# First mixer (RG-LRU): paired weight splitting, engine moves for decay, gating and small loads

A Trainium2 kernel in Tile, reviewed for correctness before it was run.

## The reference

~~~python
import math
import jax, jax.numpy as jnp
from jax import lax
import numpy as np
D_MODEL = 1024
BATCH = 1
SEQ = 256
DEPTH = 2
GRID_W = 64
CTX_LEN = 256
N_MIXERS = 2
N_MOD = 6
NORM_EPS = 1e-6
POS_BASE = 10000.0
RNN_WIDTH = 1280
RNN_HEADS = 5
RNN_BLOCK = RNN_WIDTH // RNN_HEADS
CONV_WIDTH = 4
CONV_PAD_LEFT = 2
CONV_PAD_RIGHT = CONV_WIDTH - 1 - CONV_PAD_LEFT
LRU_C = 8.0
LAMBDA_MIN = 0.9
LAMBDA_MAX = 0.999
SGU_WIDTH = 2048
SGU_HEADS = 8
SGU_GROUP = SGU_WIDTH // SGU_HEADS
CHUNK = 128
N_EXPERTS = 64
TOP_K = 8
N_GROUPS = 8
TOPK_GROUPS = 4
EXPERTS_PER_GROUP = N_EXPERTS // N_GROUPS
EXPERT_FF = 256
SHARED_FF = 256
ROUTED_SCALE = 2.5
MOE_BLOCK = 128
kernel_name = 'hybrid_rglru_sgu_moe_dit'
def rmsnorm(x, g):
    x32 = x.astype(jnp.float32)
    y = x32 * lax.rsqrt(jnp.mean(x32 * x32, axis=-1, keepdims=True) + NORM_EPS)
    return (y * g.astype(jnp.float32)).astype(x.dtype)
def layernorm(x, g, b):
    x32 = x.astype(jnp.float32)
    mu = jnp.mean(x32, axis=-1, keepdims=True)
    xc = x32 - mu
    y = xc * lax.rsqrt(jnp.mean(xc * xc, axis=-1, keepdims=True) + NORM_EPS)
    return (y * g.astype(jnp.float32) + b.astype(jnp.float32)).astype(x.dtype)
def sincos_2d(rows, d):
    quarter = d // 4
    omega = 1.0 / (POS_BASE ** (jnp.arange(quarter, dtype=jnp.float32) / quarter))
    def emb(n):
        p = jnp.arange(n, dtype=jnp.float32)[:, None] * omega[None, :]
        return jnp.concatenate([jnp.sin(p), jnp.cos(p)], axis=-1)
    er, ec = emb(rows), emb(GRID_W)
    pe = jnp.concatenate([jnp.broadcast_to(er[:, None, :], (rows, GRID_W, d // 2)),
                          jnp.broadcast_to(ec[None, :, :], (rows, GRID_W, d // 2))], axis=-1)
    return pe.reshape(rows * GRID_W, d)
def dwconv_centred(u, w, b):
    t = u.shape[1]
    up = jnp.pad(u, ((0, 0), (CONV_PAD_LEFT, CONV_PAD_RIGHT), (0, 0)))
    return sum(up[:, k:k + t] * w[k] for k in range(CONV_WIDTH)) + b
def lru_coeffs(u, r_w, r_b, i_w, i_b, lam, reset_first):
    u = u.astype(jnp.float32)
    ub = u.reshape(u.shape[:2] + (RNN_HEADS, RNN_BLOCK))
    r = jax.nn.sigmoid(jnp.einsum('bthi,hij->bthj', ub, r_w.astype(jnp.float32)).reshape(u.shape) + r_b.astype(jnp.float32))
    ig = jax.nn.sigmoid(jnp.einsum('bthi,hij->bthj', ub, i_w.astype(jnp.float32)).reshape(u.shape) + i_b.astype(jnp.float32))
    log_a = LRU_C * r * jax.nn.log_sigmoid(lam.astype(jnp.float32))
    a = jnp.exp(log_a)
    mult = jnp.sqrt(-jnp.expm1(2.0 * log_a))
    if reset_first:
        mult = mult.at[:, 0].set(1.0)
    return a, mult * ig * u
def linear_scan(a, b):
    def combine(l, r):
        return l[0] * r[0], r[0] * l[1] + r[1]
    _, h = lax.associative_scan(combine, (a, b), axis=1)
    return h
def rglru_mixer(hx, hc, w_in, conv_w, conv_b, r_w, r_b, i_w, i_b, lam, w_out, ctx_out):
    gate_x, ux = jnp.split(hx @ w_in, 2, axis=-1)
    ux = dwconv_centred(ux, conv_w, conv_b)
    uc = dwconv_centred(hc @ w_in[:, RNN_WIDTH:], conv_w, conv_b)
    yx = 0.0
    yc = 0.0
    for d in range(2):
        flip = (lambda t: jnp.flip(t, axis=1)) if d == 1 else (lambda t: t)
        a_c, b_c = lru_coeffs(flip(uc), r_w[d], r_b[d], i_w[d], i_b[d], lam[d], True)
        h_c = linear_scan(a_c, b_c)
        a_x, b_x = lru_coeffs(flip(ux), r_w[d], r_b[d], i_w[d], i_b[d], lam[d], False)
        b_x = b_x.at[:, 0].add(a_x[:, 0] * h_c[:, -1])
        yx = yx + flip(linear_scan(a_x, b_x))
        if ctx_out:
            yc = yc + flip(h_c)
    out_x = (jax.nn.gelu(gate_x) * yx.astype(hx.dtype)) @ w_out
    if not ctx_out:
        return out_x, None
    gate_c = hc @ w_in[:, :RNN_WIDTH]
    out_c = (jax.nn.gelu(gate_c) * yc.astype(hc.dtype)) @ w_out
    return out_x, out_c
def sgu_mixer(h, w_in, ln_g, ln_b, w_s, b_s, w_out):
    bsz, t, _ = h.shape
    u, v = jnp.split(jax.nn.gelu(h @ w_in), 2, axis=-1)
    v = layernorm(v, ln_g, ln_b)
    vc = v.reshape(bsz, t // CHUNK, CHUNK, SGU_HEADS, SGU_GROUP)
    sv = jnp.einsum('gpq,bnqgd->bnpgd', w_s, vc) + b_s.T[:, :, None]
    return (u * sv.reshape(bsz, t, SGU_WIDTH)) @ w_out
def swiglu(x, w_gu, w_down):
    g, u = jnp.split(x @ w_gu, 2, axis=-1)
    return (jax.nn.silu(g) * u) @ w_down
def moe_ffn(xn, router_w, router_b, w_gu, w_down, ws_gu, ws_down):
    n_tok, d = xn.shape
    scores = jax.nn.sigmoid(jnp.dot(xn.astype(jnp.float32), router_w.astype(jnp.float32)))
    sel = scores + router_b.astype(jnp.float32)
    grp_score = lax.top_k(sel.reshape(n_tok, N_GROUPS, EXPERTS_PER_GROUP), 2)[0].sum(-1)
    _, top_grp = lax.top_k(grp_score, TOPK_GROUPS)
    grp_keep = jnp.any(top_grp[:, :, None] == jnp.arange(N_GROUPS)[None, None, :], axis=1)
    keep = jnp.repeat(grp_keep, EXPERTS_PER_GROUP, axis=1)
    _, eidx = lax.top_k(jnp.where(keep, sel, -jnp.inf), TOP_K)
    gate = jnp.take_along_axis(scores, eidx, axis=1)
    gate = (gate / jnp.sum(gate, axis=-1, keepdims=True) * ROUTED_SCALE).astype(xn.dtype)
    n_assign = n_tok * TOP_K
    n_blocks = (n_assign + N_EXPERTS * (MOE_BLOCK - 1) + MOE_BLOCK - 1) // MOE_BLOCK
    n_pad = n_blocks * MOE_BLOCK
    flat_e = eidx.reshape(-1)
    flat_tok = jnp.repeat(jnp.arange(n_tok, dtype=jnp.int32), TOP_K)
    order = jnp.argsort(flat_e)
    se, stok, sw = flat_e[order], flat_tok[order], gate.reshape(-1)[order]
    counts = jax.ops.segment_sum(jnp.ones_like(flat_e), flat_e, num_segments=N_EXPERTS)
    padded = (counts + MOE_BLOCK - 1) // MOE_BLOCK * MOE_BLOCK
    pad_end = jnp.cumsum(padded)
    pad_start = pad_end - padded
    start = jnp.cumsum(counts) - counts
    dest = pad_start[se] + jnp.arange(n_assign, dtype=se.dtype) - start[se]
    buf_tok = jnp.full((n_pad,), n_tok, jnp.int32).at[dest].set(stok)
    buf_w = jnp.zeros((n_pad,), xn.dtype).at[dest].set(sw)
    block_e = jnp.minimum(jnp.searchsorted(pad_end, jnp.arange(n_blocks, dtype=pad_end.dtype) * MOE_BLOCK, side='right'), N_EXPERTS - 1)
    x_pad = jnp.concatenate([xn, jnp.zeros((1, d), xn.dtype)], axis=0)
    def expert_block(args):
        tok, w, e = args
        return swiglu(x_pad[tok], w_gu[e], w_down[e]) * w[:, None]
    y = lax.map(expert_block, (buf_tok.reshape(n_blocks, MOE_BLOCK), buf_w.reshape(n_blocks, MOE_BLOCK), block_e))
    routed = jax.ops.segment_sum(y.reshape(n_pad, d), buf_tok, num_segments=n_tok + 1)[:n_tok]
    return routed + swiglu(xn, ws_gu, ws_down)
def setup_inputs(seed: int = 0) -> dict:
    key = jax.random.key(seed)
    ks = iter(jax.random.split(key, 40))
    def nrm(shape, scale):
        return jax.random.normal(next(ks), shape, jnp.float32) * scale
    d = D_MODEL
    n_a = (DEPTH + N_MIXERS - 1) // N_MIXERS
    n_b = DEPTH // N_MIXERS
    lam_u = jax.random.uniform(next(ks), (n_a, 2, RNN_WIDTH), jnp.float32, LAMBDA_MIN, LAMBDA_MAX)
    return {
        'x': nrm((BATCH, SEQ, d), 1.0),
        'c': nrm((BATCH, d), 1.0),
        'ctx': nrm((BATCH, CTX_LEN, d), 1.0),
        'c_ctx': nrm((d,), 1.0),
        'ada_w': nrm((DEPTH, d, N_MOD * d), 0.5 * d ** -0.5),
        'ada_b': nrm((DEPTH, N_MOD * d), 0.02),
        'mix_norm_g': 1.0 + nrm((DEPTH, d), 0.02),
        'ffn_norm_g': 1.0 + nrm((DEPTH, d), 0.02),
        'a_w_in': nrm((n_a, d, 2 * RNN_WIDTH), d ** -0.5),
        'a_conv_w': nrm((n_a, CONV_WIDTH, RNN_WIDTH), CONV_WIDTH ** -0.5),
        'a_conv_b': nrm((n_a, RNN_WIDTH), 0.02),
        'a_gate_r_w': nrm((n_a, 2, RNN_HEADS, RNN_BLOCK, RNN_BLOCK), RNN_BLOCK ** -0.5),
        'a_gate_r_b': nrm((n_a, 2, RNN_WIDTH), 0.02),
        'a_gate_i_w': nrm((n_a, 2, RNN_HEADS, RNN_BLOCK, RNN_BLOCK), RNN_BLOCK ** -0.5),
        'a_gate_i_b': nrm((n_a, 2, RNN_WIDTH), 0.02),
        'a_lambda': jnp.log(lam_u) - jnp.log1p(-lam_u),
        'a_w_out': nrm((n_a, RNN_WIDTH, d), RNN_WIDTH ** -0.5),
        'b_w_in': nrm((n_b, d, 2 * SGU_WIDTH), d ** -0.5),
        'b_ln_g': 1.0 + nrm((n_b, SGU_WIDTH), 0.02),
        'b_ln_b': nrm((n_b, SGU_WIDTH), 0.02),
        'b_w_s': nrm((n_b, SGU_HEADS, CHUNK, CHUNK), CHUNK ** -0.5),
        'b_b_s': 1.0 + nrm((n_b, SGU_HEADS, CHUNK), 0.02),
        'b_w_out': nrm((n_b, SGU_WIDTH, d), SGU_WIDTH ** -0.5),
        'router_w': nrm((DEPTH, d, N_EXPERTS), d ** -0.5),
        'router_b': nrm((DEPTH, N_EXPERTS), 0.01),
        'moe_w_gu': nrm((DEPTH, N_EXPERTS, d, 2 * EXPERT_FF), d ** -0.5),
        'moe_w_down': nrm((DEPTH, N_EXPERTS, EXPERT_FF, d), EXPERT_FF ** -0.5),
        'shared_w_gu': nrm((DEPTH, d, 2 * SHARED_FF), d ** -0.5),
        'shared_w_down': nrm((DEPTH, SHARED_FF, d), SHARED_FF ** -0.5),
        'final_norm_g': 1.0 + nrm((d,), 0.02),
    }
def reference(x, c, ctx, c_ctx, ada_w, ada_b, mix_norm_g, ffn_norm_g,
              a_w_in, a_conv_w, a_conv_b, a_gate_r_w, a_gate_r_b, a_gate_i_w, a_gate_i_b, a_lambda, a_w_out,
              b_w_in, b_ln_g, b_ln_b, b_w_s, b_b_s, b_w_out,
              router_w, router_b, moe_w_gu, moe_w_down, shared_w_gu, shared_w_down, final_norm_g):
    bsz, s, d = x.shape
    rows = s // GRID_W
    x = x + sincos_2d(rows, d).astype(x.dtype)[None]
    cx = ctx
    silu_c = jax.nn.silu(c)
    silu_cc = jax.nn.silu(c_ctx)
    for i in range(DEPTH):
        kind, j = i % N_MIXERS, i // N_MIXERS
        ctx_live = any(l % N_MIXERS == 0 for l in range(i + 1, DEPTH))
        mod = silu_c @ ada_w[i] + ada_b[i]
        mod_c = silu_cc @ ada_w[i] + ada_b[i]
        sh1, sc1, g1, sh2, sc2, g2 = jnp.split(mod[:, None, :], N_MOD, axis=-1)
        csh1, csc1, cg1, csh2, csc2, cg2 = jnp.split(mod_c, N_MOD)
        hx = rmsnorm(x, mix_norm_g[i]) * (1.0 + sc1) + sh1
        if kind == 0:
            hc = rmsnorm(cx, mix_norm_g[i]) * (1.0 + csc1) + csh1
            yx, yc = rglru_mixer(hx, hc, a_w_in[j], a_conv_w[j], a_conv_b[j], a_gate_r_w[j], a_gate_r_b[j],
                                 a_gate_i_w[j], a_gate_i_b[j], a_lambda[j], a_w_out[j], ctx_live)
        else:
            yx = sgu_mixer(hx, b_w_in[j], b_ln_g[j], b_ln_b[j], b_w_s[j], b_b_s[j], b_w_out[j])
            if ctx_live:
                hc = rmsnorm(cx, mix_norm_g[i]) * (1.0 + csc1) + csh1
                yc = sgu_mixer(hc, b_w_in[j], b_ln_g[j], b_ln_b[j], b_w_s[j], b_b_s[j], b_w_out[j])
        x = x + g1 * yx
        if ctx_live:
            cx = cx + cg1 * yc
        hx = rmsnorm(x, ffn_norm_g[i]) * (1.0 + sc2) + sh2
        if ctx_live:
            hc = rmsnorm(cx, ffn_norm_g[i]) * (1.0 + csc2) + csh2
            n_c = hc.shape[0] * hc.shape[1]
            out = moe_ffn(jnp.concatenate([hc.reshape(-1, d), hx.reshape(-1, d)], axis=0), router_w[i], router_b[i],
                          moe_w_gu[i], moe_w_down[i], shared_w_gu[i], shared_w_down[i])
            cx = cx + cg2 * out[:n_c].reshape(cx.shape)
            x = x + g2 * out[n_c:].reshape(x.shape)
        else:
            out = moe_ffn(hx.reshape(-1, d), router_w[i], router_b[i], moe_w_gu[i], moe_w_down[i],
                          shared_w_gu[i], shared_w_down[i])
            x = x + g2 * out.reshape(x.shape)
    return rmsnorm(x, final_norm_g)
_first_inputs = setup_inputs
def setup_inputs(seed=0):
    import zlib
    import numpy as np
    out = dict(_first_inputs(seed))
    spreads = {}
    factors = {'a_gate_r_b': 14.739,
     'a_gate_i_b': 3.845,
     'b_ln_g': 23.699,
     'b_ln_b': 23.482,
     'b_b_s': 22.95,
     'final_norm_g': 8.488}
    for name, (base, spread) in spreads.items():
        noise = np.random.default_rng([zlib.crc32(name.encode()), seed]).standard_normal(out[name].shape)
        drawn = base * np.exp(spread * noise) if base else spread * noise
        out[name] = __import__('jax').numpy.asarray(drawn.astype(out[name].dtype))
    for name, factor in factors.items():
        out[name] = (out[name] * factor).astype(out[name].dtype)
    return out
_narrow_inputs = setup_inputs
def setup_inputs(seed=0):
    out = dict(_narrow_inputs(seed))
    wider = {'b_ln_g': 4.54, 'b_ln_b': 4.49, 'b_b_s': 4.46, 'final_norm_g': 3.19}
    for name, times in wider.items():
        mean = out[name].mean()
        out[name] = (mean + times * (out[name] - mean)).astype(out[name].dtype)
    return out
_drawn_inputs = setup_inputs
def setup_inputs(seed=0):
    import zlib
    import numpy as np
    out = dict(_drawn_inputs(seed))
    spreads = {}
    factors = {}
    for name, (base, spread) in spreads.items():
        noise = np.random.default_rng([zlib.crc32(name.encode()), seed]).standard_normal(out[name].shape)
        drawn = base * np.exp(spread * noise) if base else spread * noise
        out[name] = __import__('jax').numpy.asarray(drawn.astype(out[name].dtype))
    for name, factor in factors.items():
        out[name] = (out[name] * factor).astype(out[name].dtype)
    return out
~~~

## The kernel before

This version passed the check below.

Parts that the change does not touch are left out, as marked.

~~~python
from collections import deque
from contextlib import ExitStack
import numpy as np
import concourse.bass as bass
import concourse.tile as tile
from concourse import mybir
from concourse.bass import ds
F32 = mybir.dt.float32
F32R = mybir.dt.float32r
BF = mybir.dt.bfloat16
I32 = mybir.dt.int32
AF = mybir.ActivationFunctionType
OP = mybir.AluOpType
P = 128
D = 1024
KD = 8
T = 256
E = 64
EPS = 1e-6
RING = 8
NEXT = (0, 2, 2)
STATS_AT = 2
LN_AT = [(0, 3), (0, 7), (1, 6), (2, 3)]
ROWS_AT = [(1, 2), (1, 6)]
GATE_AT = [(1, 6), (2, 2), (2, 7), (3, 5)]
SPLIT_AT = (3, 5)
SPLIT = 3
FILL = [(1, 0, 1), (3, 2, 1), (2, 2, 1), (2, 2, 1), (1, 2, 4)]
LATE_FILL = sum(map(sum, FILL)) - 24
NAT = 2
TOP = 5
UNITS = [0] * TOP + [4] * 3 + [3] * 3 + [2] * 16 + [1] * 35 + [0] * NAT
KINDS = {"c": (4, 1, 1, 1, 1), "d": (3, 1, 2, 1, 1), "e": (2, 2, 2, 1, 1), "g": (2, 2, 1, 1, 1, 1)}
BATCHES = "cedgecdgecd"
TOP_AT = {1: 0, 3: 1, 5: 2, 7: 3, 9: 4}
# ... lines 36 to 70 left out
RK, GROUPS = make_plan()
NG = len(GROUPS)
# ... lines 73 to 91 left out
BATCH_TILES = batch_tiles()
COLS = {}
# ... lines 94 to 118 left out
CONSTS = make_consts()
# ... lines 120 to 178 left out
LOAD, LATE = 2.6, -0.3
COST = dict(step=1.46, down2=2.95, half=3.6, side=0.6, scatter=4.0, flip=0.25, gather=2.0, down=3.6)
READY = 5.0
class Stream:
# ... lines 183 to 197 left out
    def pump(self):
        while len(self.tiles) < len(self.loads) and self.slots:
# ... lines 200 to 203 left out
            t = w[0].tile([P, 2048], F32, name=w[1])
# ... lines 205 to 223 left out
def build(nc, tc, a):
    es = ExitStack()
    with es:
        pp = es.enter_context(tc.tile_pool(name="pp", bufs=1))
        rp = es.enter_context(tc.tile_pool(name="rp", bufs=1))
        ps = es.enter_context(tc.tile_pool(name="ps", bufs=6, space=bass.MemoryType.PSUM))
        ps1 = es.enter_context(tc.tile_pool(name="ps1", bufs=2, space=bass.MemoryType.PSUM))
        dr = es.enter_context(tc.tile_pool(name="dr", bufs=1, space=bass.MemoryType.DRAM))
        es.enter_context(tc.manual_schedule())
        _body(nc, tc, a, pp, rp, ps, ps1, dr)
def _body(nc, tc, a, pp, rp, ps, ps1, dr):
    V, S, G, PE = nc.vector, nc.scalar, nc.gpsimd, nc.tensor
    st = Stream(nc)
    def mm(out, lhsT, rhs, start, stop):
        PE.matmul(out, lhsT, rhs, start=start, stop=stop, skip_group_check=True)
    def mm3(out, wh, wl, xh, xl, start, stop):
        mm(out, wh, xh, start, False)
        mm(out, wh, xl, False, False)
        mm(out, wl, xh, False, stop)
    def bank(shape=(P, 512)):
        return ps.tile(list(shape), F32, name="b")
    def bcast_row(src, n, off=0):
        return bass.AP(tensor=src.tensor, offset=src.offset + off, ap=[[0, P], [1, n]])
    def w(name, ap, need=None, parts=None):
        def fn(t):
            if parts is None:
# ... lines 250 to 272 left out
    for kind, i in plan0[1:]:
# ... lines 274 to 279 left out
        elif kind == "O":
            w("a_out", a["a_o1"][i])
        elif kind == "Q":
            w("a_out", a["a_o2"])
        elif kind == "F":
            l, c, k = fillers[i]
            w("ada", a["ada_w"][l, c, k])
    orders = {}
    def moe_loads(l):
        tiles = [x for b in BATCH_TILES for x in b]
        for i, (part, q) in enumerate(tiles):
            halves = [slice(0, 1024), slice(1024, 2048)] if i >= len(tiles) - SPLIT else [slice(0, 2048)]
            def fn(t, q=q, part=part, l=l, halves=halves):
                if part == 0:
                    orders[l, q] = nc.sync.value_load(orders[l][0:1, q:q + 1], min_val=64 * l, max_val=64 * l + 63)
                e = orders[l, q]
                if part < 2:
# ... lines 297 to 300 left out
                for h in halves:
                    nc.sync.dma_start(t[:, h], src[:, h])
            st.add(f"m{part}", fn, ("order", l))
    def ffn_loads(l):
# ... lines 305 to 329 left out
    cst = pp.tile([P, CONSTS.shape[1]], F32, name="cst")
    ccs = pp.tile([P, 2, 8], F32, name="ccs")
    S.dma_start(ccs[:, 0, :], a["c"])
    S.dma_start(ccs[:, 1, :], a["cc"])
    xT = pp.tile([P, 8, T], F32, name="xT")
    def small(name, shape, src):
        t = pp.tile([P] + shape, F32, name=name)
        S.dma_start(t, src)
        return t
    C = {k: cst[:, o:o + n] for k, (o, n) in COLS.items()}
    ident = C["ident"]
    adab = pp.tile([P, 2, 6, 8], F32, name="adab")
    mixg = pp.tile([P, 2, 8], F32, name="mixg")
    onesf = pp.tile([P, P], F32, name="onesf")
    V.memset(onesf, 1.0)
    onesb = pp.tile([P, P], BF, name="onesb")
    V.memset(onesb, 1.0)
    warm_t = pp.tile([P, 1], F32, name="warm_t")
    stat = pp.tile([P, 8, 32], F32, name="stat")
    V.memset(stat, 0.0)
    for v in range(2):
        S.activation(out=stat[:, :, v], in_=ccs[:, v, :], func=AF.Silu)
    mod = pp.tile([P, 2, 6, 8], F32, name="mod")
    modc = pp.tile([P, 2, 8], F32, name="modc")
    identb = pp.tile([P, P], BF, name="identb")
    ltrib = pp.tile([P, P], BF, name="ltrib")
    rs_d = pp.tile([P, 2, P], F32, name="rs_d")
    later = {}
    def late_small():
# ... lines 359 to 361 left out
        later["s2"] = pp.tile([P, 8], F32, name="s2")
        later["rb"] = pp.tile([P, 2, 64], F32, name="rb")
        S.dma_start(later["rb"].rearrange("p l e -> p (l e)"), bcast_row(a["r_b"], 128))
    def warm(func):
        S.activation(out=warm_t, in_=onesf[:, 0:1], func=func)
    ada_ps = {}
    def ada_mm(n, k, p):
        t = st.tile(n)
# ... lines 370 to 372 left out
    def ada_done(l, c, p, tmp, name, bufs):
        r = tmp.tile([P, 512], F32, name=name, bufs=bufs)
# ... lines 375 to 378 left out
    def ada_half(n, i, p):
        t = st.tile(n)
# ... lines 381 to 384 left out
    def ada_quarter(n, i, p):
        t = st.tile(n)
# ... lines 387 to 390 left out
    def ada_quarter_done(b, p, tmp):
        r = tmp.tile([P, 512], F32, name="hf", bufs=4)[:, :P]
# ... lines 393 to 397 left out
    def ada_half_done(v, p, tmp, name, bufs):
        r = tmp.tile([P, 512], F32, name=name, bufs=bufs)[:, :256]
        V.transpose(out=r, in_=p[:, :256])
        V.tensor_tensor(out=mod[:, 1, v, :], in0=r.rearrange("p (b r) -> p b r", b=8)[:, :, 0], in1=adab[:, 1, v, :], op=OP.add)
    def ada_step(l, c, k, tmp):
        if k == 0:
            ada_ps[l, c] = bank() if (l, c) == (1, 1) else ps1.tile([P, 512], F32, name="s")
        ada_mm(st.reserve("ada"), k, ada_ps[l, c])
        if k == 7:
            ada_done(l, c, ada_ps[l, c], tmp, "hf", 4)
    def scale_of(out, sc, g):
        V.scalar_tensor_tensor(out=out, in0=sc, scalar=1.0, in1=g, op0=OP.add, op1=OP.mult)
    def rsqrt(m, n):
        y = pp.tile([P, n], F32, name=f"rq_y{n}")
        q = pp.tile([P, n], F32, name=f"rq_q{n}")
        h = pp.tile([P, n], F32, name=f"rq_h{n}")
# ... lines 414 to 423 left out
    def root(m, y, n):
        q = pp.tile([P, n], F32, name=f"rq_r{n}")
        V.reciprocal(out=q, in_=m)
        S.activation(out=y, in_=q, func=AF.Sqrt)
        V.scalar_tensor_tensor(out=m, in0=m, scalar=-0.5, in1=y, op0=OP.mult, op1=OP.mult)
        V.tensor_tensor(out=m, in0=m, in1=y, op=OP.mult)
        V.scalar_tensor_tensor(out=y, in0=m, scalar=1.5, in1=y, op0=OP.add, op1=OP.mult)
    def rstd_of(p, n, out, dg=None):
        m = pp.tile([P, n], F32, name=f"rs_m{n}")
        V.tensor_scalar(out=m, in0=p, scalar1=1.0 / D, scalar2=EPS, op0=OP.mult, op1=OP.add)
        y = pp.tile([P, n], F32, name=f"rq_y{n}")
        root(m, y, n)
        dg = rs_d if dg is None else dg
        nd = dg.shape[1]
        def spread():
            for i in range(n):
                V.tensor_scalar(out=dg[:, i % nd, :], in0=ident, scalar1=y[:, i:i + 1], scalar2=None, op0=OP.mult)
                mm(out[:, i * P:(i + 1) * P], onesf, dg[:, i % nd, :], i == 0, True)
        return y, spread
    def splitter(tmp, tiles, eng, bufs=4):
        out = []
        def get(q, last=None):
            while len(out) < min(q + 3, last or 4 * len(tiles)):
                i, c = divmod(len(out), 4)
                t = st.tile(tiles[i])[:, 512 * c:512 * c + 512]
                hi = tmp.tile([P, 512], F32R, name="wh", bufs=bufs)
                lo = tmp.tile([P, 512], F32R, name="wl", bufs=bufs)
                S.copy(out=hi, in_=t)
                eng(i, c).tensor_tensor(out=lo, in0=t, in1=hi.bitcast(F32), op=OP.subtract)
                out.append((hi, lo))
                if c == 3:
                    st.free(tiles[i])
            return out[max(q, 0)]
        return get
    def cut(parts, c):
        return [x[:, c * P:c * P + P] for x in parts]
    class Tail:
        def __init__(self, tmp, l, gain, rw, name, bufs, per=2, some=6):
            self.per, self.some = per, some
            self.tmp, self.l, self.gain, self.router = tmp, l, gain, rw is not None
            self.name, self.bufs = name, bufs
            self.csh = rs_d[:, 1, 0:64]
            self.p = ps1.tile([P, 512], F32, name="s")
# ... lines 467 to 471 left out
            if rw is not None:
                s2 = later["s2"]
                self.rws = rws = tmp.tile([P, 8, 64], F32, name="rws", bufs=1)
# ... lines 475 to 487 left out
        def square(self, dt):
            n = self.per
            if dt % n == 0:
                self.q = self.tmp.tile([P, n, T], F32, name=self.name, bufs=self.bufs)
            q = self.q[:, dt % n, :]
            S.activation(out=q, in_=xT[:, dt, :], func=AF.Square)
            if dt == 0:
                self.acc = q
            elif dt < self.some:
                G.tensor_tensor(out=self.acc, in0=self.acc, in1=q, op=OP.add)
            self.pend.append((dt, q))
        def flush(self):
            if self.router:
# ... lines 501 to 503 left out
            for k, q in self.pend:
# ... lines 505 to 508 left out
                for tt in range(2):
                    self._mm(self.ss[:, tt:tt + 1], q[:, tt * P:(tt + 1) * P], onesf[:, 0:1], k == 7)
            self.pend = []
    def mixer0(rx):
      with tc.tile_pool(name="m0", bufs=1) as mp, tc.tile_pool(name="m0t", bufs=2) as tp:
        h0t = [rx.tile([P, 4, 512], F32R, name=f"wx{i}") for i in range(4)]
        def h0(x, k):
            return h0t[2 * x + k // 4][:, k % 4, :]
        zh = mp.tile([P, 10, T], F32R, name="zh")
        zl = mp.tile([P, 10, T], F32R, name="zl")
        ys, gs = {}, {}
        rw = mp.tile([P, 8, 64], F32, name="rw")
        cw = mp.tile([P, 4, 10], F32, name="cw")
        cb = mp.tile([P, 10], F32, name="cb")
        rb_ = mp.tile([P, 2, 10], F32, name="rb_")
        ib_ = mp.tile([P, 2, 10], F32, name="ib_")
        lam = mp.tile([P, 2, 10], F32, name="lam")
        pe = tp.tile([P, 272], F32, name="T", bufs=2)
        cx = [tp.tile([P, 4, T], F32, name="I", bufs=2) for _ in range(2)]
        nc.sync.dma_start(pe, a["pe"])
        for k in (0, 4):
            nc.sync.dma_start(xT[:, k:k + 4], a["x"][:, k:k + 4])
        for k in (0, 4):
            nc.sync.dma_start(cx[k // 4], a["ctx"][:, k:k + 4])
        nc.sync.dma_start(cst[:, :P], a["cst"][:, :P])
        nc.sync.dma_start(adab, a["ada_b"])
        nc.sync.dma_start(mixg, a["mix_g"])
        st.grow(rp, "wr", RING)
        for t_, n_ in ((cw, "a_cw"), (cb, "a_cb"), (rb_, "a_rb"), (ib_, "a_ib"), (lam, "a_lam")):
            S.dma_start(t_, a[n_])
        for half, e in ((0, pe[:, :16].rearrange("p (k r) -> p k r", k=4).unsqueeze(3).to_broadcast([P, 4, 4, 64])),
                        (1, pe[:, 16:].rearrange("p (k c) -> p k c", k=4).unsqueeze(2).to_broadcast([P, 4, 4, 64]))):
            xv = xT[:, 4 * half:4 * half + 4, :].rearrange("p k (r c) -> p k r c", r=4)
            V.tensor_tensor(out=xv, in0=xv, in1=e, op=OP.add)
        p = bank()
        qx = tp.tile([P, 8, T], F32, name="us", bufs=1)
        qc = [tp.tile([P, 4, T], F32, name="uc", bufs=2) for _ in range(2)]
        for half in range(2):
            q = [qc[k // 4] if half else qx[:, k:k + 4] for k in (0, 4)]
            for k in (0, 4):
                S.activation(out=q[k // 4], in_=cx[k // 4] if half else xT[:, k:k + 4, :], func=AF.Square)
            V.tensor_tensor(out=q[0], in0=q[0], in1=q[1], op=OP.add)
            q = q[0]
            V.tensor_tensor(out=q[:, :2], in0=q[:, :2], in1=q[:, 2:], op=OP.add)
            for i in range(2):
                for tt in range(2):
                    mm(p[:, 2 * half + tt:2 * half + tt + 1], q[:, i, tt * P:(tt + 1) * P], onesf[:, 0:1], half + i + tt == 0, i == 1)
        warm(AF.Sqrt)
        rsb = bank()
        _, spread = rstd_of(p[:, 0:4], 4, rsb, tp.tile([P, 4, P], F32, name="hf", bufs=4))
        xn = [tp.tile([P, 4, T], F32, name="Tt", bufs=2) for _ in range(2)]
# ... lines 560 to 563 left out
        nz = mp.tile([P, 2, 10], F32, name="nz")
        nz2 = mp.tile([P, 2, 10], F32, name="nz2")
        s0 = mp.tile([P, 2, 10], F32, name="s0")
        s1 = mp.tile([P, 2, 10], F32, name="s1")
        s2 = mp.tile([P, 2, 10], F32, name="s2")
        sx = mp.tile([P, 8], F32, name="sx")
        sc = mp.tile([P, 8], F32, name="sc")
        users = [i for i, e in enumerate(plan0) if e[0] != "F"]
        def split_eng(i, c):
            kind, j = plan0[users[i]]
            return G if kind in "AC" and j == 0 or kind == "O" else V
        base = 8
        wq = splitter(tp, [2] + [base + i for i in users[1:]], split_eng, 7)
        def ready(n):
            wq(n - 3)
        def decay():
            S.activation(out=s0, in_=lam, func=AF.Abs)
            S.activation(out=s0, in_=s0, func=AF.Exp, scale=-1.0)
            G.tensor_scalar(out=s1, in0=s0, scalar1=2.0, scalar2=None, op0=OP.add)
            V.reciprocal(out=s1, in_=s1)
# ... lines 584 to 595 left out
        def first_quarter(b):
# ... lines 597 to 607 left out
            for k in ks:
                for half, src, s_, b_ in ((0, xn, sx, mod[:, 0, 0, :]), (1, cx, sc, modc[:, 0, :])):
                    S.activation(out=h0(0, k)[:, half * T:(half + 1) * T], in_=src[k], func=AF.Identity,
                                 scale=s_[:, k:k + 1], bias=b_[:, k:k + 1])
                if k == 0:
                    wq(-2)
            for k in ks:
                f = tp.tile([P, 2, T], F32, name="hf", bufs=4)
# ... lines 616 to 618 left out
        def h_low(k, f):
            V.tensor_tensor(out=h0(1, k), in0=f.rearrange("p s t -> p (s t)"),
                                                   in1=h0(0, k).bitcast(F32), op=OP.subtract)
        ucs = {}
        def A(h, q):
            uc = tp.tile([P, 2, 2, T], F32, name="uc", bufs=2)
            us = tp.tile([P, 2, 2, 512], F32R, name="us", bufs=1)
            ucs[h] = uc, us
            def conv(i, p):
                ft = 2 * h + i
                pv = p.rearrange("p (s t) -> p s t", s=2)
                o = uc[:, i]
                S.activation(out=o, in_=pv, func=AF.Identity, scale=cw[:, 2, ft:ft + 1], bias=cb[:, ft:ft + 1])
                for kk, (d0, d1, s0_, s1_) in ((0, (2, T, 0, T - 2)), (1, (1, T, 0, T - 1)), (3, (0, T - 1, 1, T))):
                    V.scalar_tensor_tensor(out=o[:, :, d0:d1], in0=pv[:, :, s0_:s1_], scalar=cw[:, kk, ft:ft + 1],
                                           in1=o[:, :, d0:d1], op0=OP.mult, op1=OP.add)
                of = o.rearrange("p s t -> p (s t)")
                V.tensor_copy(out=us[:, 0, i, :], in_=of)
                V.tensor_tensor(out=us[:, 1, i, :], in0=of, in1=us[:, 0, i, :].bitcast(F32), op=OP.subtract)
            ps_ = [bank(), bank()]
            steps = [(i, k) for k in range(8) for i in range(2)] if h == 0 else [(i, k) for i in range(2) for k in range(8)]
            for i, k in steps:
                if h == 0 and i == 0 and k:
                    yield
                wc = divmod(2 * k + i if h == 0 else 8 * i + k, 4)
                mm3(ps_[i], *cut(wq(q + wc[0], 4 if h == 0 and k < 7 else None), wc[1]), h0(0, k), h0(1, k), k == 0, k == 7)
                if k == 7:
                    ready(q + 8)
                    conv(i, ps_[i])
            ready(q + 11)
            roots()
        held, rooted, done = deque(), deque(), []
        first_quarter(0)
        assert st.reserve("a_in") == 2
        a0 = A(0, 0)
        for b in range(1, 4):
            for _ in range(NEXT[b - 1]):
                next(a0)
            normalise(range(2 * b, 2 * b + 2))
            first_quarter(b)
            if b == 1:
                wq(1, 4)
                decay()
        for t_ in (rb_, ib_):
            G.tensor_scalar(out=t_, in0=t_, scalar1=0.5, scalar2=None, op0=OP.mult)
        def B(h, q):
            warm(AF.Exp)
            uc, us = ucs.pop(h)
            y = ys[h] = tp.tile([P, 2, T], F32, name="hf", bufs=4)
            for jt in range(2):
                ft = 2 * h + jt
                ta, te, ti = (tp.tile([P, 2, 512], F32, name=n, bufs=2) for n in ("T", "Tt", "I"))
                pg = [bank() for _ in range(4)] if jt == 0 else [None] * 4
                def part(g, d, k):
                    mm3(pg[2 * g + d], *cut(wq(q + 2 * jt + g), 2 * d + k), us[:, 0, k, :], us[:, 1, k, :], k == 0, k == 1)
                if jt == 0:
                    for g in range(2):
                        for d in range(2):
                            part(g, d, 0)
                for g in range(2):
                    for d in range(2):
                        if jt:
                            pg[2 * g + d] = bank()
                            part(g, d, 0)
                        part(g, d, 1)
                        p = pg[2 * g + d]
                        S.activation(out=(ta, ti)[g][:, d, :], in_=p, func=AF.Tanh, scale=0.5, bias=(rb_, ib_)[g][:, d, ft:ft + 1])
                ready(q + 7 + jt)
                for d in range(2):
                    n1, n2 = nz[:, d, ft:ft + 1], nz2[:, d, ft:ft + 1]
                    S.activation(out=te[:, d, :], in_=ta[:, d, :], func=AF.Tanh, scale=n1, bias=n1)
                    S.activation(out=ta[:, d, :], in_=ta[:, d, :], func=AF.Exp, scale=n2, bias=n2)
                uv = uc[:, jt].rearrange("p s t -> p (s t)").unsqueeze(1).to_broadcast([P, 2, 512])
                V.scalar_tensor_tensor(out=te, in0=ta, scalar=1.0, in1=te, op0=OP.add, op1=OP.mult)
                V.tensor_scalar(out=ta, in0=te, scalar1=-1.0, scalar2=1.0, op0=OP.mult, op1=OP.add)
                V.scalar_tensor_tensor(out=te, in0=te, scalar=2.0, in1=te, op0=OP.subtract, op1=OP.mult)
                V.scalar_tensor_tensor(out=ti, in0=ti, scalar=1.0, in1=uv, op0=OP.add, op1=OP.mult)
                held.append((h, jt, y, ta, te, ti))
        def roots():
            while len(rooted) < len(held):
                te = held[len(rooted)][4]
                S.activation(out=te, in_=te, func=AF.Sqrt, scale=-0.25)
                rooted.append(te)
        def B_end(h, jt, y, ta, te, ti):
            V.memset(te[:, 0, T:T + 1], 0.5)
            V.memset(te[:, 1, 2 * T - 1:2 * T], 0.5)
            V.tensor_tensor(out=ti, in0=ti, in1=te, op=OP.mult)
            for d in range(2):
                r_, s_, i_ = ta[:, d, :], te[:, d, :], ti[:, d, :]
                rv = (lambda z: z[:, ::-1]) if d else (lambda z: z)
                V.tensor_tensor_scan(rv(s_[:, T:]), rv(r_[:, T:]), rv(i_[:, T:]), 0.0, OP.mult, OP.add)
                last = T if d else 2 * T - 1
                dst = s_[:, :T] if d else y[:, jt, :]
                V.tensor_tensor_scan(rv(dst), rv(r_[:, :T]), rv(i_[:, :T]), s_[:, last:last + 1], OP.mult, OP.add)
                if d:
                    V.tensor_tensor(out=y[:, jt, :], in0=y[:, jt, :], in1=dst, op=OP.add)
            if jt:
                if h < 4:
                    done.append(h)
                else:
                    gated(h)
        def Cg(i, q):
            p = bank()
            for j in range(2):
                for k in range(8):
                    mm3(p[:, j * T:(j + 1) * T], *cut(wq(q + 2 * j + k // 4), k % 4), h0(0, k)[:, :T], h0(1, k)[:, :T], k == 0, k == 7)
            ready(q + 8)
            gs[i] = tp.tile([P, 2, T], F32, name="hf", bufs=4)
            S.activation(out=gs[i].rearrange("p f t -> p (f t)"), in_=p, func=AF.Gelu_apprx_tanh)
            release()
            ready(q + 10)
            release()
        ob = {}
        def release():
            if held:
                if not rooted:
                    roots()
                rooted.popleft()
                B_end(*held.popleft())
        def gated(h):
            yv, gv = ys.pop(h), gs.pop(h)
            hi, lo = (z[:, 2 * h:2 * h + 2, :] for z in (zh, zl))
            V.tensor_tensor(out=yv, in0=yv, in1=gv, op=OP.mult)
            (G if h < 4 else V).tensor_copy(out=hi, in_=yv)
            (G if h < 4 else V).tensor_tensor(out=lo, in0=yv, in1=hi.bitcast(F32), op=OP.subtract)
        def O(i, q):
            ob[i] = bank()
            ready(q + 7)
            if i < 2:
                release()
            for j in range(2):
                for f in range(8):
                    mm3(ob[i][:, j * T:(j + 1) * T], *cut(wq(q + 2 * j + f // 4), f % 4), zh[:, f, :], zl[:, f, :],
                        j == 0 and f == 0, False)
        def Q(_, q):
            wq(q + 1)
            for i in range(4):
                for j in range(2):
                    for f in range(2):
                        mm3(ob[i][:, j * T:(j + 1) * T], *cut(wq(q + 2 * f + i // 2), 2 * i % 4 + j), zh[:, 8 + f, :], zl[:, 8 + f, :],
                            False, f == 1)
                tail.flush()
# ... lines 761 to 763 left out
        for i, (kind, j) in enumerate(plan0):
            if kind == "F":
                l, c, k = fillers[j]
                ada_step(l, c, k, tp)
                wq(4 * sum(u < i for u in users) + 1)
                continue
            if kind == "O" and j == 2:
                tail = Tail(tp, 0, mod[:, 0, 2, :], rw, "hf", 4)
            if kind == "O" and j == 2:
                warm(AF.Sqrt)
            if kind == "B":
                while done:
                    gated(done.pop())
            if i == 0:
                deque(a0, 0)
                continue
            n = st.reserve({"A": "a_in", "C": "a_in", "B": "gate", "O": "a_out", "Q": "a_out"}[kind])
            deque({"A": A, "B": B, "C": Cg, "O": O, "Q": Q}[kind](j, 4 * users.index(n - base)) or (), 0)
            if kind == "C":
                if j == 1:
                    late_small()
                    S.dma_start(rw, a["r_w"][:, 0])
                if j == 3:
                    V.tensor_copy(out=identb, in_=ident)
                    V.tensor_copy(out=ltrib, in_=C["ltri"])
# ... lines 789 to 793 left out
    def mixer1(tail):
# ... lines 795 to 803 left out
      with tc.tile_pool(name="m1", bufs=1) as mp, tc.tile_pool(name="m1t", bufs=2) as tp:
        h1 = mp.tile([P, 2, 8, T], F32R, name="h1")
        s_ = mp.tile([P, 8], F32, name="s_")
        v = [mp.tile([P, 2, 512], F32, name="v", bufs=5) for _ in range(4)]
        u = mp.tile([P, 16, T], F32, name="u")
        scale_of(s_, mod[:, 1, 1, :], mixg[:, 1, :])
        f = u
        def low(k):
            V.scalar_tensor_tensor(out=h1[:, 1, k, :], in0=f[:, k, :], scalar=mod[:, 1, 0, k:k + 1],
                                   in1=h1[:, 0, k, :].bitcast(F32), op0=OP.add, op1=OP.subtract)
        base = st.taken
        names = ["b_v"] * 8 + ["b_u"] * 8 + ["b_out"] * 8
        assert [st.reserve(n) for n in names] == list(range(base, base + 24))
        wq = splitter(tp, list(range(base, base + 24)), lambda i, c: G if i in (0, 8) else V)
        for k in range(8):
            V.scalar_tensor_tensor(out=f[:, k, :], in0=xT[:, k, :], scalar=s_[:, k:k + 1], in1=rsb[:, :T], op0=OP.mult, op1=OP.mult)
            S.activation(out=h1[:, 0, k, :], in_=f[:, k, :], func=AF.Identity, bias=mod[:, 1, 0, k:k + 1])
            if k:
                low(k - 1)
            if 0 < k < 5:
                wq(k - 3)
        low(7)
        ada_half_done(4, ada_p, tp, "z", 4)
        ws = mp.tile([P, 8, P], F32, name="ws")
        S.dma_start(ws, a["b_ws"])
        bs = mp.tile([P, 8, P], F32, name="bs")
        rw = mp.tile([P, 8, 64], F32, name="rw")
        S.dma_start(rw, a["r_w"][:, 1])
        bst = mp.tile([P, 2, 4, 6], F32, name="bst")
        mv = mp.tile([P, 2, 2], F32, name="mv")
        vr = mp.tile([P, 2], F32, name="vr")
        def proj(c, dst, after):
            pb = [bank(), bank()]
            for k in range(8):
                wts = wq(8 * c + k)
                for tt in range(2):
                    mm3(pb[tt], *(h1[:, x, k, tt * P:(tt + 1) * P] for x in range(2)), *wts, k == 0, k == 7)
            for tt in range(2):
                o = dst(c % 4, tt)
                S.activation(out=o, in_=pb[tt], func=AF.Gelu_apprx_tanh)
                after(tt, c % 4, o)
        rv = []
        def stats():
            for tt in range(2):
                V.bn_aggr(out=mv[:, tt, :], in_=bst[:, tt].rearrange("p c s -> p (c s)"))
            V.tensor_scalar(out=vr, in0=mv[:, :, 1], scalar1=EPS, scalar2=None, op0=OP.add)
            rv.append(rsqrt(vr, 2))
        rows = {}
        def ln_rows(c):
            rows[c] = [tp.tile([P, 512], F32, name="z", bufs=4) for _ in range(2)]
            for t, n in zip(rows[c], ("b_lg", "b_lb")):
                S.dma_start(t, bcast_row(a[n], 512, 512 * c))
        def ln_chunk(c):
            lg, lb = rows.pop(c)
            for tt in range(2):
                o = v[c][:, tt, :]
                V.tensor_scalar(out=o, in0=o, scalar1=mv[:, tt, 0:1], scalar2=rv[0][:, tt:tt + 1], op0=OP.subtract, op1=OP.mult)
                G.tensor_tensor(out=o, in0=o, in1=lg, op=OP.mult)
                G.tensor_tensor(out=o, in0=o, in1=lb, op=OP.add)
# ... lines 863 to 868 left out
        def proj_u(c):
            pb = [bank(), bank()]
            for k in range(8):
# ... lines 872 to 878 left out
                if (c, k) in GATE_AT:
                    b = GATE_AT.index((c, k))
                    gt.append(spatial(b))
                    if b < c:
                        gate(b)
                if (c, k) == SPLIT_AT:
                    for i in range(2):
                        split(0, i)
                wts = wq(8 * (4 + c) + k)
                for i in range(4):
                    mm3(pb[i // 2][:, T * (i % 2):T * (i % 2) + T], *cut(wts, i), h1[:, 0, k, :], h1[:, 1, k, :],
                        k == 0 and i % 2 == 0, k == 7)
            return pb
        def gelu(c, i, p):
            S.activation(out=u[:, 4 * c + 2 * i:4 * c + 2 * i + 2, :].rearrange("p f t -> p (f t)"), in_=p, func=AF.Gelu_apprx_tanh)
        def spatial(c):
            t = mp.tile([P, 4, T], F32, name="v", bufs=5)
            for i in range(2):
                p = bank()
                for j in range(2):
                    for tt in range(2):
                        mm(p[:, T * j + P * tt:T * j + P * tt + P], v[c][:, tt, P * (2 * i + j):P * (2 * i + j) + P], ws[:, 2 * c + i, :],
                           j == 0 and tt == 0, True)
                V.tensor_tensor(out=t[:, 2 * i:2 * i + 2, :].rearrange("p f (n q) -> p (f n) q", q=P),
                                in0=p.rearrange("p (n q) -> p n q", q=P),
# ... lines 904 to 909 left out
        def split(c, i):
            if c not in zl:
                zl[c] = mp.tile([P, 4, T], F32R, name="v", bufs=5)
            t = gt[c][:, 2 * i:2 * i + 2, :]
            hi = zh(c)[:, 2 * i:2 * i + 2, :]
            S.copy(out=hi, in_=t)
            (G if c > 1 and i else V).tensor_tensor(out=zl[c][:, 2 * i:2 * i + 2, :], in0=t, in1=hi.bitcast(F32), op=OP.subtract)
        gt, zl, zs = [], {}, []
        def zh(c):
            if len(zs) <= min(c, 1):
                zs.append(mp.tile([P, 12 if c else 4, T], F32R, name="h1" if c else "z0"))
            return zs[0] if c == 0 else zs[1][:, 4 * c - 4:4 * c, :]
        for c in range(4):
            pu = proj_u(c)
            if c < 3:
                for i in range(2):
                    gelu(c, i, pu[i])
                if c < len(gt):
                    gate(c)
        for c, i in ((1, 0), (1, 1)):
# ... lines 930 to 932 left out
        gate(3)
        wq(64)
        for c in range(2, 4):
            for i in range(2):
                split(c, i)
            wq(63 + c)
        tl = Tail(tp, 1, mod[:, 1, 2, :], rw, "z", 4)
        for dt in range(8):
            p = bank()
            for f in range(16):
                mm3(p[:, :T], *cut(wq(64 + 4 * dt + f // 4), f % 4), zh(f // 4)[:, f % 4, :], zl[f // 4][:, f % 4, :], f == 0, f == 15)
            tl.flush()
            if dt == 1:
# ... lines 946 to 949 left out
    def moe(l, tail):
      rsb = bank()
      with tc.tile_pool(name=f"e{l}", bufs=1) as mp, tc.tile_pool(name=f"e{l}t", bufs=2) as tp:
        rb, s2 = later["rb"], later["s2"]
        hh = mp.tile([P, 8, T], F32R, name="hh")
        hl = mp.tile([P, 8, T], F32R, name="hl")
# ... lines 956 to 958 left out
        def up(n):
            for _ in range(n):
                if ups:
# ... lines 962 to 967 left out
                    st.now += cost
        def until(tiles):
            while ups:
                t = max(st.arrival(n) for n in tiles)
# ... lines 972 to 980 left out
        def over_all(ns, gate=None, eng=None):
            wq = splitter(tp, ns, eng or lower, 3)
            p, out, at = [], [], []
            def step(k, x):
                if k + x == 0:
                    p.extend(ps1.tile([P, 512], F32, name="s") for _ in range(2))
# ... lines 987 to 995 left out
            def finish():
                f = tp.tile([P, 512], F32, name="hf", bufs=1)
                fv = f.rearrange("p (k t) -> p k t", k=2)
                hi = tp.tile([P, 2, T], F32R, name="fh", bufs=2)
                lo = tp.tile([P, 2, T], F32R, name="fl", bufs=2)
# ... lines 1001 to 1049 left out
        sc = mp.tile([P, 2, 64], F32, name="sc")
# ... lines 1051 to 1057 left out
        rsc = tp.tile([P, 512], F32, name="fl", bufs=2)[:, :T]
        S.copy(out=rsc, in_=rsb[:, :T])
        hT = tp.tile([P, 8, T], F32, name="Y", bufs=2)
# ... lines 1061 to 1072 left out
        sel = mp.tile([P, 2, 64], F32, name="sel")
        V.scalar_tensor_tensor(out=sel, in0=sc, scalar=0.5, in1=rb[:, l, :].unsqueeze(1).to_broadcast([P, 2, 64]), op0=OP.mult, op1=OP.add)
        gm = tp.tile([P, 2, P], F32, name="ht", bufs=2)[:, 0, :].rearrange("p (t g e) -> p t g e", t=2, g=8)
# ... lines 1076 to 1078 left out
        gs = mp.tile([P, 2, 8], F32, name="gs")
        V.tensor_tensor(out=gs, in0=gm[:, :, :, 0], in1=gm[:, :, :, 1], op=OP.add)
        m8 = mp.tile([P, 2, 8], F32, name="m8")
# ... lines 1082 to 1084 left out
        kp = mp.tile([P, 2, 8], F32, name="kp")
# ... lines 1086 to 1090 left out
        m8b = mp.tile([P, 2, 8], F32, name="m8b")
        mk = mp.tile([P, 2, 64], F32, name="mk")
# ... lines 1093 to 1096 left out
        mb = mp.tile([P, 2, 2, 64], BF, name="mb")
# ... lines 1098 to 1110 left out
        ag = tp.tile([P, 512], F32, name="fh", bufs=2)[:, :T].rearrange("p (t e) -> p t e", t=2)
        gsum = mp.tile([P, 2], F32, name="gsum")
        nc_ = mp.tile([P, 1], F32, name="nc_")
        kc = mp.tile([P, 1], F32, name="kc")
        V.tensor_scalar(out=kc, in0=ncol, scalar1=64.0, scalar2=C["kcol"], op0=OP.mult, op1=OP.add)
        kr = mp.tile([P, 64], F32, name="kr")
        V.scalar_tensor_tensor(out=kr, in0=nrow, scalar=64.0, in1=C["krow"], op0=OP.mult, op1=OP.add)
        junk = rs_d[:, 0, :]
        rank = mp.tile([P, 1], F32, name="rank")
        V.scalar_tensor_tensor(out=junk[:, :64], in0=kr, scalar=kc, in1=onesf[:, :64], op0=OP.is_gt, op1=OP.mult, accum_out=rank)
        pb = mp.tile([P, 128], F32, name="pb")
# ... lines 1122 to 1124 left out
        order = mp.tile([1, 64], I32, name="order")
# ... lines 1126 to 1142 left out
        agt.append(mp.tile([P, T], F32, name="agt"))
# ... lines 1144 to 1151 left out
        cape = mp.tile([P, 1], F32, name="cape")
        V.scalar_tensor_tensor(out=junk[:, :64], in0=pb[:, :64], scalar=1.0, in1=C["cap"], op0=OP.mult, op1=OP.mult, accum_out=cape)
        over = mp.tile([P, 1], F32, name="over")
# ... lines 1155 to 1158 left out
        aqt = mp.tile([P, T], BF, name="aqt")
# ... lines 1160 to 1162 left out
        agq = mp.tile([P, 2, 128], F32, name="agq")
# ... lines 1164 to 1167 left out
        flag = mp.tile([1, 1], I32, name="flag")
        V.tensor_copy(out=flag, in_=pf[0:1, 0:1])
        def overflow():
            fv = nc.values_load(flag[0:1, 0:1], min_val=0, max_val=64)
            with tc.If(fv > 0):
                pg = bank()
                mm(pg[0:64, :T], ident[:, 64:128], agt[0], True, True)
                lgt = tp.tile([P, T], F32, name="h", bufs=2)
                V.tensor_scalar(out=lgt[0:64, :], in0=agt[0][0:64, :], scalar1=cape[0:64, :], scalar2=None, op0=OP.is_gt)
                V.tensor_tensor(out=lgt[0:64, :], in0=lgt[0:64, :], in1=pg[0:64, :T], op=OP.mult)
                scr = dr.tile([64, T], F32, name=f"scr{l}")
                nc.sync.dma_start(scr, lgt[0:64, :])
                wo = tp.tile([P, 2048], F32, name="Y", bufs=2)
                with tc.For_i(0, E, 1) as r:
                    gr = tp.tile([P, T], F32, name="h", bufs=2)
                    nc.sync.dma_start(gr, scr[ds(r, 1), :].to_broadcast([P, T]))
                    fv = tp.tile([P, 512], F32, name="fl", bufs=2).rearrange("p (k t) -> p k t", k=2)
# ... lines 1185 to 1202 left out
        def build_s(b):
            s = tp.tile([P, 2, 256], F32R, name="S", bufs=2)
# ... lines 1205 to 1210 left out
        xt = mp.tile([P, 2, 2, D], F32R, name="xt")
        def gather(b, half):
            if half == 0:
                xgs[b] = tp.tile([P, 8, 256], F32, name="xg", bufs=1)
# ... lines 1215 to 1225 left out
        def slot_side(g):
# ... lines 1227 to 1231 left out
            sT = tp.tile([P, T], F32R, name="ST", bufs=3)
# ... lines 1233 to 1238 left out
            gt = tp.tile([P, 1], F32, name="gt", bufs=4)
# ... lines 1240 to 1251 left out
        def gate_up(g, ks=range(8)):
# ... lines 1253 to 1258 left out
            for k in ks:
                for q, j, o, wd in rr:
                    mm(p[o:o + wd, :], xg[:, k, b0 + o:b0 + o + wd], st.tile(wt[q][k // 4])[:, 512 * (k % 4):512 * (k % 4) + 512], k == 0, k == 7)
# ... lines 1262 to 1267 left out
            h = tp.tile([P, 256], F32, name="h", bufs=2)
# ... lines 1269 to 1271 left out
        def flip(g):
# ... lines 1273 to 1276 left out
            o = tp.tile([P, 2, P], F32, name="ht", bufs=2)
            S.copy(out=o, in_=p[:, :256].rearrange("p (k s) -> p k s", k=2))
            hts[g] = o
        def down(g):
            o_ = hts.pop(g)
            rr = runs(GROUPS[g])
            y = tp.tile([P, 2, D], F32R, name="Y", bufs=2)
            for c in range(2):
                p = bank()
                for k in range(2):
                    for q, j, o, wd in rr:
                        mm(p[o:o + wd, :], o_[:, k, o:o + wd], st.tile(wt[q][2])[:, 1024 * c + 512 * k:1024 * c + 512 * k + 512], k == 0, k == 1)
# ... lines 1289 to 1309 left out
        NB = NG // 2
# ... lines 1311 to 1369 left out
        xo = mp.tile([P, 2, 2, D], F32, name="xt")
# ... lines 1371 to 1389 left out
    with tc.tile_pool(name="rx", bufs=1) as rx:
# ... lines 1391 to 1395 left out
def kernel(**inputs):
# ... lines 1397 to 1400 left out
    aps = {k: nc.dram_tensor("in_" + k, v.shape, mybir.dt.from_np(v.dtype), kind="ExternalInput").ap()
           for k, v in arrays.items()}
    aps["out"] = nc.dram_tensor("out", (T, D), F32, kind="ExternalOutput").ap()
# ... lines 1404 to 1408 left out
~~~

## The change

The change aims to shorten the first mixer by cutting instruction count and moving work off the Vector and GpSimd engines. Weight chunks are split into high and low parts 1024 columns at a time. The recurrence coefficient `1 - x` moves from the Vector engine to the Scalar engine beside the square root. The gated output's high/low split is deferred until after the next gate block, and the small parameter loads move to the sync queue, with the decay constants computed later to match.

~~~diff
--- before.py
+++ after.py
@@ -439,20 +439,21 @@
             for i in range(n):
                 V.tensor_scalar(out=dg[:, i % nd, :], in0=ident, scalar1=y[:, i:i + 1], scalar2=None, op0=OP.mult)
                 mm(out[:, i * P:(i + 1) * P], onesf, dg[:, i % nd, :], i == 0, True)
         return y, spread
-    def splitter(tmp, tiles, eng, bufs=4):
+    def splitter(tmp, tiles, eng, bufs=4, per=1):
         out = []
         def get(q, last=None):
             while len(out) < min(q + 3, last or 4 * len(tiles)):
                 i, c = divmod(len(out), 4)
-                t = st.tile(tiles[i])[:, 512 * c:512 * c + 512]
-                hi = tmp.tile([P, 512], F32R, name="wh", bufs=bufs)
-                lo = tmp.tile([P, 512], F32R, name="wl", bufs=bufs)
+                n = 512 * per
+                t = st.tile(tiles[i])[:, 512 * c:512 * c + n]
+                hi = tmp.tile([P, n], F32R, name="wh", bufs=bufs)
+                lo = tmp.tile([P, n], F32R, name="wl", bufs=bufs)
                 S.copy(out=hi, in_=t)
                 eng(i, c).tensor_tensor(out=lo, in0=t, in1=hi.bitcast(F32), op=OP.subtract)
-                out.append((hi, lo))
-                if c == 3:
+                out.extend((hi[:, o:o + 512], lo[:, o:o + 512]) for o in range(0, n, 512))
+                if c + per == 4:
                     st.free(tiles[i])
             return out[max(q, 0)]
         return get
     def cut(parts, c):
@@ -534,9 +535,9 @@
         nc.sync.dma_start(adab, a["ada_b"])
         nc.sync.dma_start(mixg, a["mix_g"])
         st.grow(rp, "wr", RING)
         for t_, n_ in ((cw, "a_cw"), (cb, "a_cb"), (rb_, "a_rb"), (ib_, "a_ib"), (lam, "a_lam")):
-            S.dma_start(t_, a[n_])
+            nc.sync.dma_start(t_, a[n_])
         for half, e in ((0, pe[:, :16].rearrange("p (k r) -> p k r", k=4).unsqueeze(3).to_broadcast([P, 4, 4, 64])),
                         (1, pe[:, 16:].rearrange("p (k c) -> p k c", k=4).unsqueeze(2).to_broadcast([P, 4, 4, 64]))):
             xv = xT[:, 4 * half:4 * half + 4, :].rearrange("p k (r c) -> p k r c", r=4)
             V.tensor_tensor(out=xv, in0=xv, in1=e, op=OP.add)
@@ -570,11 +571,11 @@
         sc = mp.tile([P, 8], F32, name="sc")
         users = [i for i, e in enumerate(plan0) if e[0] != "F"]
         def split_eng(i, c):
             kind, j = plan0[users[i]]
-            return G if kind in "AC" and j == 0 or kind == "O" else V
+            return G if (kind, j) in (("A", 0), ("O", 0)) or kind == "O" and c == 0 else V
         base = 8
-        wq = splitter(tp, [2] + [base + i for i in users[1:]], split_eng, 7)
+        wq = splitter(tp, [2] + [base + i for i in users[1:]], split_eng, 4, 2)
         def ready(n):
             wq(n - 3)
         def decay():
             S.activation(out=s0, in_=lam, func=AF.Abs)
@@ -655,11 +656,9 @@
             for _ in range(NEXT[b - 1]):
                 next(a0)
             normalise(range(2 * b, 2 * b + 2))
             first_quarter(b)
-            if b == 1:
-                wq(1, 4)
-                decay()
+        decay()
         for t_ in (rb_, ib_):
             G.tensor_scalar(out=t_, in0=t_, scalar1=0.5, scalar2=None, op0=OP.mult)
         def B(h, q):
             warm(AF.Exp)
@@ -689,16 +688,16 @@
                     S.activation(out=te[:, d, :], in_=ta[:, d, :], func=AF.Tanh, scale=n1, bias=n1)
                     S.activation(out=ta[:, d, :], in_=ta[:, d, :], func=AF.Exp, scale=n2, bias=n2)
                 uv = uc[:, jt].rearrange("p s t -> p (s t)").unsqueeze(1).to_broadcast([P, 2, 512])
                 V.scalar_tensor_tensor(out=te, in0=ta, scalar=1.0, in1=te, op0=OP.add, op1=OP.mult)
-                V.tensor_scalar(out=ta, in0=te, scalar1=-1.0, scalar2=1.0, op0=OP.mult, op1=OP.add)
-                V.scalar_tensor_tensor(out=te, in0=te, scalar=2.0, in1=te, op0=OP.subtract, op1=OP.mult)
+                V.scalar_tensor_tensor(out=ta, in0=te, scalar=2.0, in1=te, op0=OP.subtract, op1=OP.mult)
                 V.scalar_tensor_tensor(out=ti, in0=ti, scalar=1.0, in1=uv, op0=OP.add, op1=OP.mult)
-                held.append((h, jt, y, ta, te, ti))
+                held.append((h, jt, y, te, ta, ti))
         def roots():
             while len(rooted) < len(held):
-                te = held[len(rooted)][4]
+                ta, te = held[len(rooted)][3:5]
                 S.activation(out=te, in_=te, func=AF.Sqrt, scale=-0.25)
+                S.activation(out=ta, in_=ta, func=AF.Identity, scale=-1.0, bias=onesf[:, 0:1])
                 rooted.append(te)
         def B_end(h, jt, y, ta, te, ti):
             V.memset(te[:, 0, T:T + 1], 0.5)
             V.memset(te[:, 1, 2 * T - 1:2 * T], 0.5)
@@ -715,9 +714,9 @@
             if jt:
                 if h < 4:
                     done.append(h)
                 else:
-                    gated(h)
+                    gated(h)()
         def Cg(i, q):
             p = bank()
             for j in range(2):
                 for k in range(8):
@@ -736,12 +735,17 @@
                 rooted.popleft()
                 B_end(*held.popleft())
         def gated(h):
             yv, gv = ys.pop(h), gs.pop(h)
-            hi, lo = (z[:, 2 * h:2 * h + 2, :] for z in (zh, zl))
             V.tensor_tensor(out=yv, in0=yv, in1=gv, op=OP.mult)
-            (G if h < 4 else V).tensor_copy(out=hi, in_=yv)
-            (G if h < 4 else V).tensor_tensor(out=lo, in0=yv, in1=hi.bitcast(F32), op=OP.subtract)
+            def parts():
+                hi, lo = (z[:, 2 * h:2 * h + 2, :] for z in (zh, zl))
+                if h < 4:
+                    S.copy(out=hi, in_=yv)
+                else:
+                    V.tensor_copy(out=hi, in_=yv)
+                V.tensor_tensor(out=lo, in0=yv, in1=hi.bitcast(F32), op=OP.subtract)
+            return parts
         def O(i, q):
             ob[i] = bank()
             ready(q + 7)
             if i < 2:
@@ -770,16 +774,16 @@
             if kind == "O" and j == 2:
                 tail = Tail(tp, 0, mod[:, 0, 2, :], rw, "hf", 4)
             if kind == "O" and j == 2:
                 warm(AF.Sqrt)
-            if kind == "B":
-                while done:
-                    gated(done.pop())
+            parts = [gated(done.pop()) for _ in done] if kind == "B" else ()
             if i == 0:
                 deque(a0, 0)
                 continue
             n = st.reserve({"A": "a_in", "C": "a_in", "B": "gate", "O": "a_out", "Q": "a_out"}[kind])
             deque({"A": A, "B": B, "C": Cg, "O": O, "Q": Q}[kind](j, 4 * users.index(n - base)) or (), 0)
+            for z in parts:
+                z()
             if kind == "C":
                 if j == 1:
                     late_small()
                     S.dma_start(rw, a["r_w"][:, 0])
~~~

## The check

The check is the build for the chip, then a run in the instruction-level simulator with its race detector on. The run must end, and the outputs must be finite and agree with the reference within bounds. The ways it can end:

A. it passes
B. a data race: two accesses to the same memory (SBUF, PSUM or DRAM) that nothing orders, a PSUM bank conflict among them
C. a semaphore race: a wait that different increments can meet, or an increment or clear that is not ordered with a wait and can change what the wait sees
D. deadlock or hang: instructions wait on each other for ever, whether the build finds the cycle, the simulator stops, or the run times out
E. NaN or inf turns up in an output or on the way
F. wrong values: finite, but they differ from the reference by more than the check allows
G. a read of memory that was never written or still holds another tile's data, or an access out of bounds
H. the build refuses the kernel: no space, an operand or instruction that the hardware rules do not allow, or a check of the builder such as low-precision accumulation
I. the chip stops the program with an error

## The review, before the run

**Paired splitter, slots.** `wh` and `wl` go from seven tiles of 512 columns to four of 1024, eight chunks in all. Pair m (chunks 2m, 2m+1) reuses the slot of chunks 2m-8 and 2m-7. Before, chunk 2m waited for 2m-7, so the new wait reaches no later.

These prefetch points were checked against matmuls already emitted:
- In `A`, `ready(q + 8)` reuses q-2 and q-1. `ready(q + 11)` rounds up to 12 chunks and reuses q..q+3, whose matmuls all precede it.
- In `B`, `ready(q+7+jt)` reaches q+8 and reuses q-2 and q-1.
- In `Cg`, `ready(q + 10)` reuses q and q+1 after all sixteen products.
- In `O`, `ready(q + 7)` rounds to q+8 and again reuses q-2 and q-1.

No slot wait points at later code, so there is no cycle.

**Splitter, indexing.** `c` is now 0 or 2, and `c + per == 4` frees the stream tile once, after its last pair. With `c` 0 or 2 a pair never crosses a stream tile, and `last=4` and `4 * len(tiles)` are even, so rounding up to a pair never passes them. Callers with the default `per=1` are unchanged. `cut` on `hi[:, o:o + 512]` stays inside its half.

**First block.** `wq(-2)` now emits chunks 0 and 1. With `wq(1, 4)` gone, the first `next(a0)` calls `wq(0, 4)`, which emits chunks 2 and 3 and frees tile 2. That still falls between `first_quarter(1)` and `first_quarter(2)`, so the order of frees and loads is kept.

**Role swap in B.** With x = 1-a in `te`, `ta` becomes (x-2)x = -(1-a²). `held.append((h, jt, y, te, ta, ti))` swaps the two. `roots` takes `[3:5]`, applies Sqrt with -0.25 to the second and `Identity` with scale -1 and bias 1 to the first. `B_end` receives a and 0.5·sqrt(1-a²), as before. `release` calls `roots()` if none is ready, so no entry reaches `B_end` unconverted. Both tags have equal shape and `bufs=2`.

**Popping while iterating.** `[gated(done.pop()) for _ in done]` would drop one item of two, so the length of `done` matters. Tags `T`, `Tt` and `I` have two slots, and each `B` fills both. Both `B_end` calls of block h must therefore precede block h+1, otherwise the earlier version would have deadlocked. `done` then holds exactly one entry at `B(h+1)` for h = 0..3, and the comprehension takes it. Head 4 goes through `gated(h)()`.

**Deferred parts.** The product `yv *= gv` is emitted before `B`, and the copy and subtraction after it. `zh` and `zl` for head 3 are written after `B(4)` and before `O` reads `f` 0..7. `yv` holds its `hf` slot through one `B`, but `B` writes no `hf` tile, since `y` is first written in `B_end`. Four slots suffice.

**Small loads and decay.** The five loads on `nc.sync` follow the ring's first eight loads, which go to fresh slots and wait on no reader. `decay()` still precedes every `B`, and `cw` and `cb` are first read at k = 7. Tile orders each reader after its DMA.

**Numerics.** 1 - x is one fp32 multiply-add on either engine. `S.copy` into float32r is already how the splitter makes its high part. PSUM use does not change.

**Space, the least certain place.** `wh` plus `wl` grow from 28 to 32 KiB per partition and nothing shrinks. Estimate before the change: ring 64, `wx` 32, `m0` about 23, `m0t` 76, and `pp` about 16 KiB, or some 211 KiB. That is already above the roughly 208 KiB the Trainium skill's SBUF page calls usable after descriptor scratch. Since that version built, this kernel must have a larger share of the 224 KiB. About 215 KiB should fit, but the scratch setting and the width of `cst` are not shown.

Chances: A 83%, B 1%, C 1%, D 3%, E 1%, F 2%, G 1%, H 7%, I 1%.

Forecast: A

## The result

The version passed the check. It also gave the right result on a Trainium2 chip.

## Which parts matter

Each of these was run through the same check:

- the change without its part at lines 448 to 538 (from `t = st.tile(tiles[i])[:, 512 * c:512 * c + 512]`) of the kernel before: passed the check
- the change without its part at lines 574 to 661 (from `return G if kind in "AC" and j == 0 or kind == "O" else V`) of the kernel before: passed the check

## Why

**Role swap in the decay arithmetic.** `B` leaves x = 1-a in `te` and (x-2)x = a²-1 in `ta`, then stores `held.append((h, jt, y, te, ta, ti))`. `roots` takes `[3:5]`. It applies Sqrt at scale -0.25 to the second tile, giving 0.5·sqrt(1-a²). It applies `Identity` at scale -1 with bias 1 to the first, giving a. `B_end` unpacks the same two values as before.

Both in-place ScalarE operations are emitted before `B_end` reads the tiles, because `release` calls `roots()` when `rooted` is empty. Tile orders VectorE behind them. Two slips would break this (not run):
- Leaving the old order in `held` would send -x/4 to the square root, which is negative.
- Dropping the `Identity` would scan with 1-a, which is finite and wrong.

**Popping while iterating.** `[gated(done.pop()) for _ in done]` handles one entry and would drop one of two. It is safe because `T`, `Tt` and `I` have two slots each and every `B` fills both. If a `B_end` of block h stood after `B(h+1)`, ScalarE would wait for a VectorE read placed behind VectorE work that itself needs ScalarE. The earlier version has the same slots and the same `release` calls and it passed, so one entry is present at `B(h+1)`, h = 0..3. A second entry would leave a head's `zh` and `zl` unwritten (not run).

**Deferred split.** `z()` runs in the same trip as `B`. The earlier version wrote head 3 at the start of the `B(4)` trip, and `O` reads `f` 0..7, so every `O`, and `Q` after it, must already come after that trip. `B` writes no `hf` tile, because `y` is first written in `B_end`. Holding `yv` through one `B` therefore takes no slot that `B` needs.

**Paired splitter.** Four slots of two chunks let pair m replace chunks 2m-8 and 2m-7. A stream tile holds four chunks, so rounding up to a pair never touches a later stream tile. `if c + per == 4` frees the tile after its second pair. With the old `if c == 3`, `c` would be 0 or 2 in the paired call and that call would free no tile (not run).

**What the shorter versions show.** The call `splitter(tp, ..., split_eng, 4, 2)` stays when lines 448 to 538 are restored, so the signature must have stayed too. That body ignores `per`, leaving four slots of 512 columns. `ready(q + 8)` in `A` then asks for the slot of chunk q+3 while, for h > 0, the matmuls of `i == 1` that read q+3 come later in the code. It still passed: those matmuls are not queued behind the waiting copy and need nothing that follows it. Tile 2 is also freed later there, when k = 2 asks for chunk 3, and that passed too.

Restoring lines 574 to 661 brings back seven single slots and `decay()` at `b == 1`, with the small loads still on `nc.sync`. That passed, so the later `decay()` is not needed for correctness. Tile makes it wait for `lam` at either place.

**Space.** `wh` and `wl` take 32 KiB per partition, against 28 KiB before. The build accepted it. The margin left is not shown.

**Not settled.** The role swap and the deferred split are in all three passing runs, and no run isolates them. The body of `first_quarter`, most of `Stream` and the contents of `plan0` are left out above.

## On a chip

This version also gave the right result on a Trainium2 chip. Nothing printed here shows whether the simulator models the table contents. The Trainium skill's page "ScalarE: Activation LUTs" says a function missing from the active set writes wrong values without a fault, and that the compiler back end normally prevents this. The same page lists identity among the fillers found in every set, so the new `Identity` beside `Sqrt` should need no extra table load.

## The review in hindsight

The forecast was right. The steps that decided it were the algebra of the swap carried through `held`, `roots` and `B_end`, and the count of entries in `done` taken from the two slots of `T`, `Tt` and `I`. The first rests on printed lines; the second rests on printed lines and on the earlier version having passed.

Two points were weaker. "No slot wait points at later code, so there is no cycle" is a sound argument, but its test is stricter than needed. The version with lines 448 to 538 restored has slot waits on later matmuls and still passes, because PE can reach them. A reader who used that test to predict a deadlock would be wrong. What decides here, with every engine's order fixed by `tc.manual_schedule()`, is whether the awaited reader, or anything it needs in turn, is the waiter's own result or sits behind the waiter in some engine's order.

The space estimate started from a baseline of "some 211 KiB", above the limit it cited, for a version known to build. It could only support the 4 KiB difference, not the margin. The review named this as its least certain place and gave H only 7%, which was reasonable.

## What to carry to other kernels

When two tiles swap roles, follow each through the tuple that carries it to its last reader and write down the value at each step. When a slot count changes, ask whether the reader being waited for, or anything that reader needs first, is the waiter's own result or is queued behind the waiter on some engine. A reader that merely comes later in the code need not deadlock, as the passing version with four single-chunk slots shows. When chunks are built in groups, check that the condition that frees their source can still be met with the new step.
